# A change to a kernel

A Trainium2 kernel in raw Bass. Each change is traced through the code before it is run; then its result is given, and at the end why.

## The inputs

From the reference program:

~~~python
D_MODEL = 1024
BATCH = 1
SEQ = 512
DEPTH = 1
CHUNK = 64
SGU_BLOCK = 128
D_A = 1024
A_GROUPS = 8
A_GROUP_DIM = D_A // A_GROUPS
D_B = 1024
POOL_WINDOWS = (2, 4, 8, 16)
B_GROUPS = len(POOL_WINDOWS)
B_GROUP_DIM = D_B // B_GROUPS
D_C = 1024
CONV_WIDTH = 3
N_BRANCH = 3
SPLIT_SIZES = (D_A, D_A, D_A, D_B, D_B, D_C, D_C, D_C, D_C, N_BRANCH * D_MODEL)
N_IN = sum(SPLIT_SIZES)
SPLIT_OFFSETS = tuple(int(o) for o in np.cumsum(SPLIT_SIZES)[:-1])
RMS_EPS = 1e-6
LN_EPS = 1e-5
DEPTH_2 = 2
N_EVEN = (DEPTH_2 + 1) // 2
N_ODD = DEPTH_2 // 2
EPS = 1e-6
W_A = 1024
S5_GROUP = 16
S5_GROUPS = W_A // S5_GROUP
S5_STATE = 64
S5_DT_MIN = 1e-3
S5_DT_MAX = 1e-1
W_B = 1024
CONV_K = 31
EV_INNER = W_A + W_B
EV_IN = 2 * W_A + 3 * W_B
GLA_HEADS = 4
GLA_DV = 2048
GLA_DK = GLA_DV // 2
GLA_HK = GLA_DK // GLA_HEADS
GLA_HV = GLA_DV // GLA_HEADS
GLA_LOWRANK = 16
GLA_TAU = 16.0
GLA_CHUNK = 64
OD_IN = 2 * GLA_DK + 2 * GLA_DV + GLA_LOWRANK
_drawn_inputs = setup_inputs
def setup_inputs(seed=0):
    out = dict(first_inputs(seed))
    for name, value in second_inputs(seed + 1).items():
        if name != "x":
            out[name + "_2"] = value
    return out
def setup_inputs(seed=0):
    import zlib
    import numpy as np
    out = dict(_drawn_inputs(seed))
    spreads = {}
    factors = {'sgu_ln_g': 4.017,
     'sgu_ln_b': 8.0,
     'sgu_b': 3.22,
     'pool_b': 8.0,
     'conv_b': 8.0,
     's5_lambda_re_2': 200.0,
     's5_b_glu_2': 8.0,
     'conv_ln_b_2': 3.204,
     's5_lambda_im_2': 28.376,
     's5_log_dt_2': 30.528,
     's5_b_re_2': 38.88,
     's5_b_im_2': 39.656,
     's5_c_re_2': 39.024,
     's5_c_im_2': 38.84}
    for name, (base, spread) in spreads.items():
        noise = np.random.default_rng([zlib.crc32(name.encode()), seed]).standard_normal(out[name].shape)
        drawn = base * np.exp(spread * noise) if base else spread * noise
        out[name] = __import__('jax').numpy.asarray(drawn.astype(out[name].dtype))
    for name, factor in factors.items():
        out[name] = (out[name] * factor).astype(out[name].dtype)
    return out
~~~

## The kernel

This version passes the check below. Parts that the changes do not touch are left out, as marked.

~~~python
from contextlib import ExitStack
import numpy as np
import concourse.bass as bass
from concourse import mybir
F32 = mybir.dt.float32
F32R = mybir.dt.float32r
U32 = mybir.dt.uint32
ALU = mybir.AluOpType
ACT = mybir.ActivationFunctionType
P = 128
SEQ = 512
D = 1024
KT = D // P
TT = SEQ // P
NC = 512
# ... lines 16 to 24 left out
S5_GROUP = 16
SEG, SEG_CH = 8, 16
T4 = 4
NCH = SEQ // T4
FB = 4
PAIRS = D // (2 * S5_GROUP)
# ... lines 31 to 48 left out
def _add(name, chunks=0, side=0, a=0, d=0, lo=None):
    JOBS.append((name, chunks, side, a, d, lo))
def _section(name, a=0, d=0, chunks=4):
    for u in range(2):
        _add(f"{name}.{u}", chunks, 0, a, d)
# ... lines 54 to 65 left out
for _i in range(2):
    _add(f"sgu.{_i}", side=1, d=4)
for _i in range(2):
# ... lines 69 to 72 left out
for _i in range(2):
# ... lines 74 to 78 left out
_section("g2", a=4)
_section("c_b", d=4)
_section("c_z", a=4)
_section("w_c", d=4)
_section("w_out", d=4)
_add("u_t.0", side=4, lo=("h", 20))
_add("u_t.1", side=4, lo=("h", 24))
_add("b_vg.0", 4, 0, 4)
_add("b_vg.1", 4, 0, 4)
_section("a_in", a=4)
for _u in range(2):
    _add(f"s5_t.{_u}", side=1, a=4)
for _i in range(4):
    _add(f"s5_z.{_i}", side=1, a=4)
# ... lines 93 to 103 stand in the diff
_add("ev_a.1", 4, 0, 4)
_section("pw", d=4)
_section("ev_b", d=4)
_add("regroup")
_add("u2_t.0", side=4, lo=("h", 44))
_add("u2_t.1", side=4, lo=("h", 48))
_add("lr", a=1)
# ... lines 111 to 115 left out
def used_after(name):
    return _sum(1, NAMES.index(name) + 1)
def side_after(name, k=0):
    i = NAMES.index(name)
    return _sum(2, i) + (k if k else JOBS[i][2])
def act_after(name, k=0):
    i = NAMES.index(name)
    return _sum(3, i) + (k if k else JOBS[i][3])
# ... lines 124 to 126 left out
UNITS = [j[0] for j in JOBS if j[1]]
N_STATIC = _sum(1, len(JOBS))
PAIRED = {chunks_before(f"b_vg.{i}") + q for i in range(4) for q in range(4)}
def transfers(n, since=0):
    return sum(2 if m in PAIRED else 1 for m in range(n % RING, n + 1, RING) if m >= since)
# ... lines 132 to 138 stand in the diff
HSEQ_ACT, HSEQ_DVE = 6, 12
def out_at(last):
    return QK_AT if last else QK_AT + 4
def head_base(h):
    return h * HEAD_CHUNKS + (N_STATIC + 4)
def loaded(h, at, last=False):
    before = 16 * transfers(N_STATIC - RING) + 32
    return h * 80 + before + {V_AT: 16, R_AT: 32, QK_AT: 48 if last else 64, QK_AT + 4: 80}[at]
W_IN = {n: i * D for i, n in enumerate(
    ["a_u", "a_v", "a_z", "b_p", "b_z", "c_h", "c_b", "c_c", "c_z", "g0", "g1", "g2"])}
EV_IN = {n: i * D for i, n in enumerate(["a_in", "a_z2", "b_val", "b_gate", "b_z2"])}
# ... lines 150 to 156 left out
    def wait(self, n=None):
        self.eng.wait_ge(self.sem, self.base + (self.n if n is None else n))
def three_branch_s5_gla_kernel(nc, a, out):
    ctx = ExitStack()
    with ctx:
# ... lines 162 to 175 left out
        def put(name, where, shape, dt=F32, skip=0):
            return nc.alloc_sbuf_tensor_at(name, [P, *shape], dt, offset=at[where] + skip, align_bytes=4)
# ... lines 178 to 180 left out
        HH = put("HH", "HH", [KT, SEQ], F32R)
        HL = put("HL", "HL", [KT, SEQ], F32R)
        YH = put("YH", "YH", [KT, SEQ], F32R)
        YL = put("YL", "YL", [KT, SEQ], F32R)
# ... lines 185 to 189 left out
        CH = put("CH", "R1", [KT, PPAD + SEQ])
        U = put("U", "R2", [KT, SEQ])
        X = put("X", "R3", [TT, D])
        WIN = put("WIN", "R3", [3, PPAD + SEQ])
# ... lines 194 to 205 left out
        GRE = put("GRE", "YH", [PAIRS, 5, S5_GROUP])
        GNI = put("GNI", "YH", [PAIRS, 5, S5_GROUP], skip=10240)
        TM = put("TM", "YH", [PAIRS, 64], skip=20480)
# ... lines 209 to 214 left out
        DT2 = put("DT2", "R3", [PAIRS, 64], skip=4096)
        LS = put("LS", "R6", [20, PAIRS], skip=1536)
        LAM = put("LAM", "LAM", [3, PAIRS])
        DCOL = put("DCOL", "SMALL", [PAIRS])
# ... lines 219 to 221 left out
        ST1 = put("ST1", "SMALL", [2, PAIRS])
        ST2 = put("ST2", "PRM", [2, PAIRS])
        STAT = put("STAT", "SMALL", [4, 4], skip=272)
        BNA = put("BNA", "SMALL", [4, 2], skip=336)
        EPS = put("EPS", "SMALL", [2], skip=368)
        BNS = put("BNS", "R6", [TT, 2, 6])
        CP = put("CP", "R1", [KT, CPAD + SEQ])
# ... lines 229 to 236 stand in the diff
        BZ = put("BZ", "R5", [KT, SEQ])
        XN2 = put("XN2", "R5", [TT, D])
        MU = put("MU", "R6", [SEQ])
        RS = put("RS", "R6", [SEQ])
        ONES = put("ONES", "R6", [P], skip=2048)
        GLUV = put("GLUV", "R6", [2, NC], skip=4096)
        GATEV = put("GATEV", "R4", [2, NC])
        SQ = put("SQ", "R3", [KT, SEQ])
        TAB = put("TAB", "R6", [2, PAIRS, SEG_CH])
        LAM64 = put("LAM64", "R6", [3, PAIRS], skip=4096)
        Q0 = put("Q0", "R6", [2, PAIRS, SEG_CH // 2], skip=4608)
        SEGV = put("SEGV", "R5", [2, 2, PAIRS, SEG])
# ... lines 249 to 255 stand in the diff
        BC = put("BC", "R1", [2, SEQ], skip=8192)
        ET = put("ET", "R1", [2, SEQ], skip=12288)
        LWR = put("LWR", "R4", [KT, LOWRANK], skip=8192)
        LWH = put("LWH", "R4", [KT, P], F32R)
# ... lines 260 to 265 left out
        YG2 = put("YG2", "R5", [TT, D])
        JUNK2 = put("JUNK2", "YL", [2, NC])
        V2 = put("V2", "R5", [TT, HV])
        RR = put("RR", "R5", [4, SEQ], skip=8192)
        ATS = put("ATS", "R6", [TT, P])
        CMASK = put("CMASK", "R6", [P], skip=2048)
        SMASK = put("SMASK", "R6", [2 * SEQ], skip=2560)
        GU = put("GU", "R6", [HK], skip=6656)
# ... lines 274 to 279 left out
        ON = put("ON", "YL", [TT, HV], skip=8192)
        KX = put("KX", "YL", [2, SEQ], skip=8192)
        QX = put("QX", "YL", [2, SEQ], skip=12288)
        PS = ctx.enter_context(nc.psum_tensor("PS", [P, 8, NC], F32))
# ... lines 284 to 291 stand in the diff
        w_neg, w_summed = sem("w_neg"), [sem(f"w_summed{i}") for i in range(RING)]
        banks_act, banks_dve, side_done = sem("banks_act"), sem("banks_dve"), sem("side_done")
        act_seq, dve_seq, pool_seq = sem("act_seq"), sem("dve_seq"), sem("pool_seq")
        h_hi, h_lo, y_hi, y_lo = sem("h_hi"), sem("h_lo"), sem("y_hi"), sem("y_lo")
        prm_in, lam_in, c_in, b_in, sg_in, ln_in, lam_wide, bs_in = (sem(n) for n in (
            "prm_in", "lam_in", "c_in", "b_in", "sg_in", "ln_in", "lam_wide", "bs_in"))
        pw_in, x_again, frow_in, wt_in, vt_in, t6_in, x1_out, x1_in, prow0_in = (sem(n) for n in (
            "pw_in", "x_again", "frow_in", "wt_in", "vt_in", "t6_in", "x1_out", "x1_in", "prow0_in"))
        s5_out, zeros_out = sem("s5_out"), sem("zeros_out")
# ... lines 301 to 317 left out
        powers, carried, fixed = sem("powers"), sem("carried"), sem("fixed")
# ... lines 319 to 337 left out
        def col(name, kt, n=1):
# ... lines 339 to 359 left out
        def _(sp):
# ... lines 361 to 366 left out
            for name, n in rows:
                src = a[name][0] if name == "conv_w" else a[name]
                sp.dma_start(PR[r0:r0 + 8 * n, 0, :], src.rearrange("k (r p) -> (k r) p", p=P)).then_inc(prm_in, 16)
                r0 += 8 * n
            sp.dma_start(PR[r0:r0 + 4, 0, :], a["gla_norm_g_2"].rearrange("o (r p) -> (o r) p", p=P)).then_inc(prm_in, 16)
# ... lines 372 to 381 stand in the diff
                    sp.wait_ge(w_neg, n - RING - SUM_FROM + 1)
                elif n >= RING:
                    sp.wait_ge(w_lo, n - RING + 1)
                if n in PAIRED:
                    for b in range(2):
                        sp.dma_start(WR[:, slot, :, 256 * b:256 * b + 256],
                                     src[:, D * b:D * b + 256].rearrange("(k p) n -> p k n", p=P)).then_inc(w_loaded[slot], 16)
                    return
                sp.dma_start(WR[:, slot, :, :], src.rearrange("(k p) n -> p k n", p=P)).then_inc(w_loaded[slot], 16)
            def c_tables():
                for i, name in enumerate(("s5_c_re_2", "s5_c_im_2", "s5_c_re_2")):
                    sp.dma_start(CRAW[:, :, i, :], a[name][0].rearrange("(t x) p n -> (x p) t n", x=8)).then_inc(c_in, 16)
            def unit(name, src, col0, cols=NC):
# ... lines 395 to 398 left out
            def section(name, src, col0, rows=D):
                n0 = chunks_before(name + ".0")
                per = rows // (2 * P)
                if n0 < RING or summed(n0 + 4) or summed(n0 - 4):
                    for u in range(2):
                        if u and n0 < RING:
                            c_tables()
                        for q in range(per):
                            chunk(n0 + u * per + q, src[q * 2 * P:(q + 1) * 2 * P, col0 + u * NC:col0 + (u + 1) * NC])
                    return
                with sp.Fori(0, 2) as u:
                    for q in range(per):
                        slot = q % RING
                        sp.wait_ge(w_lo, u * per + (n0 + q - RING + 1))
                        sp.dma_start(WR[:, slot, :, :],
                                     src[q * 2 * P:(q + 1) * 2 * P, bass.ds(u * NC + col0, NC)]
                                     .rearrange("(k p) n -> p k n", p=P)).then_inc(w_loaded[slot], 16)
            w_in, ev_in = a["w_in"][0], a["ev_w_in_2"][0]
# ... lines 417 to 423 stand in the diff
                                 TMP[rows, 0, 0:64].unsqueeze(1).to_broadcast([64, PAIRS, 64])).then_inc(zeros_out, 16)
# ... lines 425 to 432 stand in the diff
                for b in range(2):
                    for g in range(2):
                        half = slice(64 * g, 64 * g + 64)
                        sp.dma_start(d_wt[half, ri, :, half].rearrange("p (r b) n -> p b r n", b=2)[:, b],
# ... lines 437 to 443 stand in the diff
            section("w_a", a["w_branch_a"][0], 0)
            section("b_z", w_in, W_IN["b_z"])
            section("g1", w_in, W_IN["g1"])
            sp.wait_ge(d_ready, 4)
            sp.wait_ge(s5_out, 16 * S5_OUT)
            sp.dma_start(X[:, :, :], x_d).then_inc(x_again, 16)
            section("c_h", w_in, W_IN["c_h"])
            sp.wait_ge(side_done, side_after("pool.1"))
# ... lines 452 to 456 left out
            section("w_out", a["w_out"][0], 0)
            vg_unit(0)
            sp.wait_ge(x1_done, 4)
            sp.dma_start(tokens(d_x1), X[:, :, :]).then_inc(x1_out, 16)
# ... lines 461 to 467 stand in the diff
            section("a_in", ev_in, EV_IN["a_in"])
# ... lines 469 to 488 stand in the diff
            unit("pw.0", a["conv_w_pw_2"][0], 0)
            sp.wait_ge(sq_used, KT)
            sp.dma_start(X1[:, :, :], tokens(d_x1)).then_inc(x1_in, 16)
            sp.wait_ge(banks_dve, dve_after("y_t.1"))
            sp.dma_start(LWR[:, :, :], a["od_w_in_2"][0][:, 6 * D:6 * D + LOWRANK].rearrange("(k p) n -> p k n", p=P)).then_inc(lw_in, 16)
            unit("pw.1", a["conv_w_pw_2"][0], NC)
            section("ev_b", ev_out[D:2 * D, :], 0)
            sp.wait_ge(weights_used, used_after("pw.1"))
            sp.dma_start(PROW0[:, :], a["norm_post_2"][0:1, :].broadcast_to([P, D])).then_inc(prow0_in, 16)
            od_in, od_out = a["od_w_in_2"][0], a["od_w_out_2"][0]
            def head_chunk(n, j, pieces):
# ... lines 500 to 503 left out
                for c0, width, src in pieces:
                    sp.dma_start(WR[:, j % RING, :, c0:c0 + width],
                                 src.rearrange("(k p) n -> p k n", p=P)).then_inc(w_loaded[j % RING], 16)
# ... lines 507 to 540 left out
        def _(pool):
# ... lines 542 to 579 left out
            pool.wait_ge(banks_act, act_after("params"))
# ... lines 581 to 645 left out
            pool.wait_ge(banks_act, act_after("c_t"))
# ... lines 647 to 659 left out
            pool.tensor_tensor(TM[:, :, :], TM[:, :, :], DT2[:, :, :], ALU.add).then_inc(pool_t, 1)
            pool.wait_ge(side_done, side_after("w_t.1"))
            for ri in range(2):
                pool.tensor_copy(WST[:, ri, :, 0:T4 - 1, :],
                                 WST[:, ri, :, T4 - 1:T4, :].to_broadcast([P, PAIRS, T4 - 1, S5_GROUP])).then_inc(pool_rep, 1)
            pool.wait_ge(side_done, side_after("sgu.1"))
            pool.memset(CH[:, :, 0:PPAD], 0.0).then_inc(pads, 1)
            pool.wait_ge(s5_out, 16 * S5_OUT)
# ... lines 668 to 670 left out
            pool.wait_ge(weights_used, used_after("w_c.1"))
            pool.memset(S[:, :, :, 0:1], 0.0).then_inc(states, 1)
# ... lines 673 to 731 left out
        def _(act):
# ... lines 733 to 738 left out
            def split(count=4):
                for n in range(state["chunk"], min(state["chunk"] + count, N_STATIC)):
                    act.wait_ge(w_loaded[n % RING], 16 * transfers(n))
                    if n >= RING:
                        act.wait_ge(weights_used, n - RING + 1)
                    act.activation(WH[:, n % RING, :, :], WR[:, n % RING, :, :], ACT.Copy).then_inc(w_hi, 1)
                    if summed(n):
                        act.activation(WL[:, n % RING, :, :], WR[:, n % RING, :, :], ACT.Copy, scale=-1.0).then_inc(w_neg, 1)
                state["chunk"] = min(state["chunk"] + count, N_STATIC)
# ... lines 748 to 753 left out
            def turned(job, kt0, vec):
                for m in range(4):
                    act.wait_ge(side_done, side_after(job, m + 1))
                    act.activation(HH[:, kt0 + m, :], bank(job, m), ACT.Copy, scale=col(vec, kt0 + m)).then_inc(h_hi, 1)
            def hsplit(n, j0, count, value):
                for j in range(j0, j0 + count):
                    act.wait_ge(w_loaded[j % RING], value)
                    act.wait_ge(weights_used, n + (j - RING + 1))
                    act.activation(WH[:, j % RING, :, :], WR[:, j % RING, :, :], ACT.Copy).then_inc(w_hi, 1)
            def evac(job, outs, func, waits=None, inc=banks_act, **kw):
                act.wait_ge(weights_used if job in UNITS else side_done,
                            used_after(job) if job in UNITS else side_after(job))
                for m, o in enumerate(outs):
                    if waits:
                        waits(m)
                    extra = {k: v(m) for k, v in kw.items()}
                    src = bank(job, m)
                    if job.startswith("a_z2"):
                        src = src.rearrange("p (c t) -> p c t", t=T4)
                    act.activation(o, src, func, **extra).then_inc(inc, 1)
# ... lines 774 to 776 left out
            def via_tmp(job, func, to=TMP, banks=range(4), **kw):
                act.wait_ge(weights_used, used_after(job))
                for m in banks:
# ... lines 780 to 782 left out
                    act.activation(to[:, state["hi"] % 2, :], bank(job, m), func, **extra).then_inc(banks_act, 1)
                    state["hi"] += 1
            def y_halves(ready, count, src, kts):
                for kt in kts:
                    act.wait_ge(ready, count(kt))
                    act.activation(YH[:, kt, :], src(kt), ACT.Copy).then_inc(y_hi, 1)
# ... lines 789 to 793 left out
            act.wait_ge(side_done, side_after("params"))
            for i, n in enumerate((116, 128, 120)):
                act.activation(PRM[:, 128 * i:128 * i + n], bank("params", i)[:, 0:n], ACT.Copy).then_inc(banks_act, 1)
            act.activation(LS[:, 0:3, :].rearrange("p i r -> p (i r)"), bank("params", 3)[:, 0:96], ACT.Copy).then_inc(banks_act, 1)
            act.activation(DCOL[:, :], bank("params", 3)[:, 96:P], ACT.Copy).then_inc(banks_act, 1)
            act.wait_ge(banks_act, act_after("params"))
# ... lines 800 to 813 left out
            def v_free(m):
                act.wait_ge(side_done, side_after("h_t.1"))
            split()
            evac("a_v.0", [V[:, m, 0:NC] for m in range(4)], ACT.Gelu_apprx_tanh, waits=v_free)
            split()
            evac("a_v.1", [V[:, m, NC:D] for m in range(4)], ACT.Gelu_apprx_tanh)
            act.wait_ge(side_done, side_after("c_t"))
            for i, (lags, sign) in enumerate(((GRE, 1.0), (GNI, -1.0))):
                for m in range(2):
                    for g in range(2):
                        half = slice(64 * g, 64 * g + 64)
                        src = bank("c_t", 2 * (i ^ g) + m).rearrange("p (r g q) -> p r g q", g=2, q=S5_GROUP)
                        act.activation(lags[half, 16 * m:16 * m + 16, 0, :], src[half, :, g, :], ACT.Copy, scale=sign).then_inc(banks_act, 1)
            split()
            evac("a_u.0", [U[:, m, :] for m in range(4)], ACT.Gelu_apprx_tanh)
            split()
            evac("a_u.1", [U[:, 4 + m, :] for m in range(4)], ACT.Gelu_apprx_tanh)
            act.wait_ge(v_std, 4)
            act.activation(STAT[:, 2, :], BNA[:, :, 1], ACT.Sqrt, bias=EPS[:, 1:2]).then_inc(v_std, 1)
            split(2)
            act.wait_ge(pool_t, 1)
            act.wait_ge(side_done, side_after("sgu_t"))
            for m in range(2):
# ... lines 837 to 843 stand in the diff
            def wts_out(i):
                act.wait_ge(side_done, side_after(f"w_t.{i}"))
                for m in range(2):
                    act.activation(WTS[:, 0, 8 * i + 4 * m:8 * i + 4 * m + 4, :].rearrange("p r n -> p (r n)"),
                                   bank(f"w_t.{i}", m), ACT.Copy).then_inc(banks_act, 1)
# ... lines 849 to 851 left out
            evac("g0.0", [G[:, m, :] for m in range(4)], ACT.Sigmoid)
            wts_out(1)
            split()
            evac("g0.1", [G[:, 4 + m, :] for m in range(4)], ACT.Sigmoid)
            for i in range(2):
                act.wait_ge(side_done, side_after(f"k.{i}"))
                if i:
                    act.wait_ge(lagged, 1)
                for m in range(4):
                    half, r0 = slice(64 * (m % 2), 64 * (m % 2) + 64), 8 * (m // 2)
                    act.activation(KS[half, r0:r0 + 8, :, :], bank(f"k.{i}", m)[half, :].rearrange("p (r l q) -> p r l q", r=8, l=T4),
                                   ACT.Copy).then_inc(banks_act, 1)
            act.wait_ge(s5_out, 16 * S5_OUT)
# ... lines 865 to 877 left out
            act.wait_ge(weights_used, used_after("w_a.1"))
# ... lines 879 to 901 left out
            act.wait_ge(weights_used, used_after("w_b.1"))
# ... lines 903 to 909 left out
            act.wait_ge(weights_used, used_after("c_z.1"))
            for u in range(2):
                for kt in range(4 * u, 4 * u + 4):
                    act.wait_ge(m_acc, 8 + kt + 1)
                    act.activation(HH[:, kt, :], M[:, kt, :], ACT.Copy).then_inc(h_hi, 1)
                split()
            load_sqrt()
            act.wait_ge(h_lo, 16)
# ... lines 918 to 933 left out
            for u in range(2):
                split()
                act.wait_ge(weights_used, used_after(f"a_in.{u}"))
                if u == 0:
                    act.wait_ge(tmp_free, 20)
                for j in range(T4):
                    act.activation(AS[:, u, :, j, :], bank(f"a_in.{u}", j).rearrange("p (g q) -> p g q", q=S5_GROUP),
                                   ACT.Copy).then_inc(banks_act, 1)
# ... lines 942 to 944 left out
            for i in range(4):
                act.wait_ge(side_done, side_after(f"s5_z.{i}"))
                for m in range(4):
                    r0 = 8 * i + 4 * (m % 2)
                    act.activation(S[:, m // 2, r0:r0 + 4, 1:NCH],
                                   bank(f"s5_z.{i}", m).rearrange("p (r c) -> p r c", c=NCH)[:, :, 0:NCH - 1],
                                   ACT.Copy).then_inc(banks_act, 1)
# ... lines 952 to 956 left out
            act.wait_ge(tmp_free, 24)
            evac("a_z2.0", [chunked(AZ[:, m, :]) for m in range(4)], ACT.Silu)
            split()
            evac("a_z2.1", [chunked(AZ[:, 4 + m, :]) for m in range(4)], ACT.Silu)
# ... lines 961 to 981 stand in the diff
                    act.activation(chunked(HH[:, kt, :], True), YA[:, kt, :].rearrange("p (t c) -> p t c", t=T4), ACT.Copy).then_inc(h_hi, 1)
            split()
            via_tmp("glu.0", ACT.Sigmoid, GLUV, bias=lambda m: col("b_glu", m))
            ya_halves(range(4))
            split()
            via_tmp("glu.1", ACT.Sigmoid, GLUV, bias=lambda m: col("b_glu", 4 + m))
            ya_halves(range(4, 8))
            split()
            act.wait_ge(h_lo, 32)
            evac("ev_a.0", [YO[:, m, 0:NC] for m in range(4)], ACT.Copy)
# ... lines 992 to 998 left out
            act.activation(RS[:, :], bank("moments", 1), ACT.Sqrt, bias=EPS[:, 0:1]).then_inc(banks_act, 1)
# ... lines 1000 to 1014 left out
            for u in range(2):
                if u:
                    split()
                for m in range(4):
                    kt = 4 * u + m
                    act.wait_ge(banks_dve, dve_after(f"pw.{u}", m + 1))
                    act.activation(HH[:, kt, :], BZ[:, kt, :], ACT.Copy).then_inc(h_hi, 1)
            split()
            load_sqrt()
            act.wait_ge(h_lo, 40)
# ... lines 1025 to 1042 left out
            act.activation(LR[0:LOWRANK, :], PS[0:LOWRANK, 0, :], ACT.Copy).then_inc(banks_act, 1)
            A, B = [PS[:, m, :] for m in range(4)], [PS[:, 4 + m, :] for m in range(4)]
            def qk_out(n, banks):
                act.wait_ge(weights_used, n)
# ... lines 1047 to 1050 left out
            def head(h, last):
# ... lines 1052 to 1073 left out
                act.wait_ge(weights_used, n + 4)
# ... lines 1075 to 1078 left out
                act.wait_ge(weights_used, n + 8)
                for m in range(4):
                    act.activation(RR[:, m, :], B[m], ACT.Silu).then_inc(r_copied, 1)
# ... lines 1082 to 1116 left out
        def _(dve):
            seq = Order(dve, dve_seq)
            state = {"chunk": 0, "via": 0}
            def split(count=4):
                for n in range(state["chunk"], min(state["chunk"] + count, N_STATIC)):
                    if summed(n):
                        continue
                    s = n % RING
                    dve.wait_ge(w_hi, n + 1)
                    dve.tensor_tensor(WL[:, s, :, :], WR[:, s, :, :], WH[:, s, :, :].bitcast(F32),
                                      ALU.subtract).then_inc(w_lo, SUM_TO - SUM_FROM + 1 if n == SUM_TO else 1)
                state["chunk"] = min(state["chunk"] + count, N_STATIC)
            def done(job):
                dve.wait_ge(weights_used if job in UNITS else side_done,
                            used_after(job) if job in UNITS else side_after(job))
            def tile_done(job, t, n0):
                if t < TT - 1:
                    dve.wait_ge(tiles_done, n0 + t + 1)
                else:
                    dve.wait_ge(weights_used, used_after(job))
# ... lines 1137 to 1139 left out
            def turned(job, kt0, vec, version):
                for m in range(4):
                    kt = kt0 + m
                    dve.wait_ge(h_hi, 8 * version + kt + 1)
                    dve.scalar_tensor_tensor(HL[:, kt, :], bank(job, m), col(vec, kt), HH[:, kt, :].bitcast(F32),
                                             ALU.mult, ALU.subtract).then_inc(h_lo, 1)
# ... lines 1146 to 1151 left out
            def y_low(version, src, kts):
                for kt in kts:
                    dve.wait_ge(y_hi, 8 * version + kt + 1)
                    dve.tensor_tensor(YL[:, kt, :], src(kt), YH[:, kt, :].bitcast(F32), ALU.subtract).then_inc(y_lo, 1)
            def h_low(version, src, kts):
                for kt in kts:
                    dve.wait_ge(h_hi, 8 * version + kt + 1)
                    dve.tensor_tensor(HL[:, kt, :], src(kt), HH[:, kt, :].bitcast(F32), ALU.subtract).then_inc(h_lo, 1)
            def ya_low(kts):
                for kt in kts:
                    dve.wait_ge(h_hi, 24 + kt + 1)
                    dve.tensor_tensor(HL[:, kt, :].rearrange("p (c t) -> p c t", t=T4), chunked(YA[:, kt, :]),
                                      HH[:, kt, :].rearrange("p (c t) -> p c t", t=T4).bitcast(F32), ALU.subtract).then_inc(h_lo, 1)
            def times_tmp(dsts, src=TMP):
                for i, (job, m, d) in enumerate(dsts):
                    dve.wait_ge(banks_act, act_after(job, m + 1))
                    dve.tensor_tensor(d, d, src[:, state["via"] % 2, :], ALU.mult).then_inc(tmp_free, 1)
# ... lines 1169 to 1175 left out
            dve.wait_ge(banks_act, act_after("params"))
# ... lines 1177 to 1185 left out
            for t in range(TT):
                dve.wait_ge(banks_act, act_after("a_v.1", t + 1))
# ... lines 1188 to 1232 left out
            for i in range(2):
                dve.wait_ge(banks_act, act_after(f"k.{i}"))
# ... lines 1235 to 1251 left out
            def windows(k):
                w = POOL_WINDOWS[k]
                for kt in (2 * k, 2 * k + 1):
                    dve.wait_ge(banks_act, act_after(f"b_p.{kt // 4}", kt % 4 + 1))
                    src, step = CH[:, kt, :], 1
                    slot = 0
                    while step < w:
                        seq.inc(dve.tensor_tensor(WIN[:, slot, PPAD:], src[:, PPAD:], src[:, PPAD - step:PPAD - step + SEQ], ALU.add))
                        src, slot, step = WIN[:, slot, :], slot ^ 1, 2 * step
# ... lines 1261 to 1284 left out
            for i in range(2):
                done(f"pool.{i}")
                for m in range(4):
# ... lines 1288 to 1293 left out
                    if m == 0:
                        dve.wait_ge(banks_act, act_after(f"b_z.{i}"))
# ... lines 1296 to 1314 left out
            dve.wait_ge(banks_act, act_after("g1.1"))
# ... lines 1316 to 1319 left out
            for u in range(2):
                split()
                done(f"c_c.{u}")
                dve.wait_ge(banks_act, act_after(f"c_h.{u}"))
# ... lines 1324 to 1326 left out
                dve.wait_ge(side_done, side_after("pool.1"))
# ... lines 1328 to 1353 left out
            dve.wait_ge(banks_act, act_after("g2.1"))
# ... lines 1355 to 1361 left out
            for t in range(TT):
                dve.tensor_tensor(X[:, t, 0:NC], bank("w_out.0", t), X[:, t, 0:NC], ALU.add).then_inc(banks_dve, 1)
# ... lines 1364 to 1369 left out
            for t in range(TT):
                tile_done("w_out.1", t, 0)
                dve.tensor_tensor(X[:, t, NC:D], bank("w_out.1", t), X[:, t, NC:D], ALU.add).then_inc(banks_dve, 1)
# ... lines 1373 to 1393 left out
            def recurrence():
# ... lines 1395 to 1398 left out
                dve.wait_ge(banks_act, act_after("s5_z.3"))
# ... lines 1400 to 1436 left out
                for b in range(FIX_BLOCKS):
                    for q in range(2):
                        made = []
                        for ri in range(2):
                            fix, into, by, end, op = correction(b, ri, q, ri)
                            seq.wait(used[ri])
                            made.append(seq.inc(dve.tensor_tensor(fix, by, end, ALU.mult)))
                            yield 0.59
                        for ri in range(2):
                            fix, into, by, end, op = correction(b, ri, q, ri)
                            seq.wait(made[ri])
                            used[ri] = seq.inc(dve.tensor_tensor(into, into, fix, op))
                            yield 0.59
                    if b % 4 == 3:
                        seq.wait(used[1])
                        dve.memset(BNA[:, 0, 0:1], 0.0).then_inc(fixed, 1)
            def convolve(n):
                for kt, k, s in todo[conv["i"]:conv["i"] + n]:
                    w = PRM[:, 8 * (VEC_CONV + k) + kt:8 * (VEC_CONV + k) + kt + 1]
                    if k == 0:
                        dve.wait_ge(tmp_free, 18 + 2 * (kt // 2))
                        if kt >= 2:
                            dve.wait_ge(conv_done, kt - 1)
                        conv[s] = seq.inc(dve.tensor_scalar(TMP[:, s, :], CP[:, kt, 0:SEQ], w, col("conv_b_2", kt), ALU.mult, ALU.add))
                    else:
                        seq.wait(conv[s])
                        last = k == CONV_K - 1
                        o = dve.scalar_tensor_tensor(CP[:, kt, CPAD:] if last else TMP[:, s, :], CP[:, kt, k:k + SEQ], w,
                                                     TMP[:, s, :], ALU.mult, ALU.add)
                        if last:
                            o.then_inc(conv_done, 1)
                        else:
                            conv[s] = seq.inc(o)
                    conv["i"] += 1
# ... lines 1471 to 1474 left out
            convolve(28)
            gate_value(1)
            convolve(92)
            s5 = recurrence()
            recur(s5, 21.0)
            gate_value(2)
            recur(s5, 21.0)
# ... lines 1482 to 1489 stand in the diff
                    dve.tensor_tensor(YL[:, kt, :], bank(f"y_t.{i}", m), YH[:, kt, :].bitcast(F32), ALU.subtract).then_inc(y_lo, 1)
                    dve.tensor_tensor(YA[:, kt, :], bank(f"y_t.{i}", m), AZ[:, kt, :], ALU.mult).then_inc(banks_dve, 1)
                    convolve(i)
            dve.memset(ONES[:, :], 1.0 / D).then_inc(ones_in, 1)
            seq.wait()
            convolve(20)
            for u in range(2):
                if u:
                    convolve(2)
                    ya_low(range(4))
                    convolve(14)
                dve.wait_ge(banks_dve, dve_after(f"y_t.{u}"))
# ... lines 1502 to 1512 left out
            dve.wait_ge(banks_act, act_after("moments"))
# ... lines 1514 to 1521 left out
            for u in range(2):
# ... lines 1523 to 1525 left out
                if u == 0:
                    dve.wait_ge(banks_act, act_after("b_z2.1"))
# ... lines 1528 to 1533 left out
            dve.wait_ge(banks_dve, dve_after("y_t.1"))
            dve.memset(LWH[:, :, :].bitcast(F32), 0.0).then_inc(lw_zero, 1)
            dve.memset(LWL[:, :, :].bitcast(F32), 0.0).then_inc(lw_zero, 1)
            dve.wait_ge(banks_act, act_after("ev_a.1"))
            done("ev_b.0")
            for t in range(TT):
                dve.tensor_tensor(YO[:, t, 0:NC], bank("ev_b.0", t), YO[:, t, 0:NC], ALU.add).then_inc(banks_dve, 1)
# ... lines 1541 to 1547 left out
            for t in range(TT):
                tile_done("ev_b.1", t, TT - 1)
                dve.tensor_tensor(YO[:, t, NC:D], bank("ev_b.1", t), YO[:, t, NC:D], ALU.add).then_inc(banks_dve, 1)
# ... lines 1551 to 1572 left out
            def head(h, last):
# ... lines 1574 to 1661 left out
                for u in range(0 if last else 2):
                    if u:
                        hsplit(n, HEAD_CHUNKS + V_AT, 2)
                    dve.wait_ge(weights_used, n + (out_at(last) + 2 * (u + 1)))
# ... lines 1666 to 1696 left out
        def _(pe):
            state = {"n": 0}
            def free(name):
                i = NAMES.index(name)
                if i < 2:
                    return
                prev = JOBS[i - 2]
                if _sum(3, i - 1):
                    pe.wait_ge(banks_act, _sum(3, i - 1))
                if _sum(4, i - 1):
                    pe.wait_ge(banks_dve, _sum(4, i - 1))
                if prev[5]:
                    pe.wait_ge(h_lo if prev[5][0] == "h" else y_lo, prev[5][1])
            def free_bank(name, m):
                i = NAMES.index(name)
                if i < 2:
                    return
                a, d = JOBS[i - 2][3:5]
                if (a, d) == (4, 0):
                    pe.wait_ge(banks_act, _sum(3, i - 2) + m + 1)
                elif (a, d) == (0, 4):
                    pe.wait_ge(banks_dve, _sum(4, i - 2) + m + 1)
                elif m == 0:
                    free(name)
# ... lines 1721 to 1726 left out
            def unit(n0, out_banks, acts, kt_ready, rows, tok=None, slot0=0, per=4, chunks=None, bank_ready=None,
                     by_tile=False):
                if by_tile:
                    for m in range(4):
                        for q in range(4):
# ... lines 1732 to 1740 left out
                            if m == 3:
                                mm.then_inc(weights_used, 1)
# ... lines 1743 to 1745 left out
                for q in chunks or range(per):
# ... lines 1747 to 1761 left out
                    mm.then_inc(weights_used, 1)
# ... lines 1763 to 1768 left out
            def ready(s, version):
                return lambda kt: pe.wait_ge(s, 8 * version + min(kt, 7) + 1)
            H, Y = acts_of(HH, HL), acts_of(YH, YL)
            def section(name, acts, r, rows=False, tok=tile, per=4, units=(0, 1), by_tile=False):
                for u in units:
                    job = f"{name}.{u}"
                    if by_tile:
                        free(job)
                    unit(chunks_before(job), [bank(job, m) for m in range(4)], acts, r if u == 0 else (lambda kt: None),
                         rows, tok, per=per, by_tile=by_tile and u == 1,
                         bank_ready=None if by_tile else (lambda m: free_bank(job, m)))
            def turn(job, srcs):
                for m, four in enumerate(srcs):
                    free_bank(job, m)
                    for t, (src, wait) in enumerate(four):
                        if wait:
                            wait()
                        mm = pe.transpose(bank(job, m)[:, t * P:(t + 1) * P], src, ident[:, :])
                    mm.then_inc(side_done, 1)
            def turn_tokens(job, x, s, tok=tile):
                for i in range(2):
                    free(f"{job}.{i}")
                for t in range(TT):
                    pe.wait_ge(s, t + 1)
                    for kt in range(KT):
                        mm = pe.transpose(tok(bank(f"{job}.{kt // 4}", kt % 4), t), x[:, t, kt * P:(kt + 1) * P],
                                          ident[:, :])
                        if t == TT - 1:
                            mm.then_inc(side_done, 1)
# ... lines 1798 to 1803 left out
            pe.transpose(bank("params", 3)[:, 0:P], PRL[:, :], ident[:, :]).then_inc(side_done, 1)
# ... lines 1805 to 1812 left out
            mm.then_inc(side_done, 1)
# ... lines 1814 to 1818 left out
            mm.then_inc(side_done, 1)
            section("a_z", H, ready(h_lo, 0))
            def w_t(i):
# ... lines 1822 to 1827 left out
                mm.then_inc(side_done, 1)
# ... lines 1829 to 1834 left out
            pe.wait_ge(banks_act, act_after("sgu_t"))
            for i in range(2):
# ... lines 1837 to 1842 left out
                mm.then_inc(side_done, 1)
            pe.wait_ge(pool_g, 1)
            pe.wait_ge(pool_rep, 2)
            for i in range(2):
                for m in range(4):
                    free_bank(f"k.{i}", m)
                    for r in range(8):
                        oc, g = 2 * i + m // 2, m % 2
                        pr, half = 8 * oc + r, slice(64 * g, 64 * g + 64)
# ... lines 1852 to 1856 left out
                mm.then_inc(side_done, 1)
# ... lines 1858 to 1861 left out
            for i in range(2):
# ... lines 1863 to 1870 left out
                mm.then_inc(side_done, 1)
# ... lines 1872 to 1883 left out
            for u in range(2):
                pe.wait_ge(banks_act, act_after(f"a_in.{u}"))
                free(f"s5_t.{u}")
                for m in range(4):
                    for r in range(4):
                        pr = 4 * m + r
                        mm = pe.transpose(bank(f"s5_t.{u}", m)[:, r * P:(r + 1) * P],
                                          AS[:, u, 2 * pr:2 * pr + 2, :, :].rearrange("c g j q -> c (g j q)"), ident[:, :])
                mm.then_inc(side_done, 1)
            pe.wait_ge(wt_in, 32)
            for i in range(4):
                free(f"s5_z.{i}")
                pe.wait_ge(banks_act, act_after("s5_t.0" if i < 2 else "s5_t.1"))
                for m in range(4):
                    for r in range(4):
                        pr = 8 * i + 4 * (m % 2) + r
                        mm = pe.matmul(bank(f"s5_z.{i}", m)[:, r * P:(r + 1) * P], WT[m // 2][:, pr, :], UT[:, pr, :],
                                       start=True, stop=True)
# ... lines 1902 to 1925 stand in the diff
                    pe.wait_ge(conv_done, kt + 1)
                    mm = pe.matmul(bank("moments", 0), ONES[:, :], CP[:, kt, CPAD:], start=(kt == 0), stop=(kt == KT - 1))
                if kts[-1] == KT - 1:
                    mm.then_inc(side_done, 1)
            def ev_a(u, chunks):
                unit(chunks_before(f"ev_a.{u}"), [bank(f"ev_a.{u}", m) for m in range(4)], H,
                     ready(h_lo, 3) if u == 0 else (lambda kt: None), True, tile, chunks=chunks,
                     bank_ready=lambda m: free_bank(f"ev_a.{u}", m))
            ev_a(0, (0, 1, 2, 3))
            pe.wait_ge(ones_in, 1)
            free("moments")
# ... lines 1937 to 1950 left out
            unit(N_STATIC, B, H, ready(h_lo, 5), False, chunks=(0, 1, 2),
                 bank_ready=lambda m: pe.wait_ge(h_lo, 40 + m + 1))
            pe.wait_ge(lw_lo, 1)
            pe.wait_ge(h_lo, 48)
# ... lines 1955 to 1959 left out
            unit(N_STATIC, B, H, nowait, False, chunks=(3,))
            pe.wait_ge(banks_act, act_after("lr"))
# ... lines 1962 to 1978 left out
            def head(h, last):
# ... lines 1980 to 1987 left out
                unit(n + V_AT, A, H, nowait, True, tile, bank_ready=lambda m: pe.wait_ge(y2_add, h * 8 + (4 + m + 1)))
                pe.wait_ge(g_read, h * 2 + 2)
                unit(n + R_AT, B, H, nowait, False)
# ... lines 1991 to 2028 left out
                if not last:
                    pe.wait_ge(st_done, h * HST + HST)
                    unit(n + QK_AT, B, H, nowait, False, chunks=(0, 1))
# ... lines 2032 to 2036 left out
                if not last:
                    unit(n + QK_AT, B, H, nowait, False, chunks=(2, 3))
# ... lines 2039 to 2066 left out
~~~

## The check

Each version is built for the chip and then run in the instruction-level simulator with its race detector on. The run must end, and the outputs must be finite and agree with the reference within bounds. A version can fail by a data race, a semaphore race, a deadlock, NaN or inf, wrong values, a read of memory that it has not written, or a refusal by the build. The simulator fills memory that was never written with NaN and refuses most reads of bytes that still belong to an earlier tile.

## Change 1, to the kernel above

~~~diff
--- before.py
+++ after.py
@@ -93,11 +93,12 @@
 _add("b_vg.2", 4, 0, 4)
 _add("b_vg.3", 4, 0, 4)
 _section("a_z2", a=4)
-_section("b_z2", a=4)
+_add("b_z2.0", 4, 0, 4)
 for _i in range(2):
     _add(f"s5_y.{_i}", side=4, a=4)
-for _i in range(2):
-    _add(f"y_t.{_i}", side=4, d=4)
+_add("y_t.0", side=4, d=4)
+_add("b_z2.1", 4, 0, 4)
+_add("y_t.1", side=4, d=4)
 _section("glu", a=4)
 _add("ev_a.0", 4, 0, 4)
 _add("moments", side=1, a=1, d=1)
@@ -132,7 +133,7 @@
 SUM_FROM, SUM_TO = chunks_before("a_in.0"), chunks_before("ev_b.0")
 def summed(n):
     return isinstance(n, int) and SUM_FROM <= n < SUM_TO
-S5_OUT = 14
+S5_OUT = 11
 HEAD_CHUNKS = 16
 V_AT, R_AT, QK_AT = 0, 4, 8
 HST = 5
@@ -229,8 +230,8 @@
         UT = put("UT", "R2", [PAIRS, NCH])
         YA = put("YA", "R2", [KT, SEQ])
         WT = [put("WT_re", "R3", [PAIRS, P]), put("WT_im", "R5", [PAIRS, P])]
-        VT = [put("VT_0", "R3", [2, PAIRS // 2, P]), put("VT_1", "HL", [2, PAIRS // 2, P])]
-        T6 = [put("T6_0", "R5", [PAIRS // 2, P], skip=8192), put("T6_1", "HH", [PAIRS // 2, P])]
+        VT = put("VT", "R3", [2, 2, PAIRS // 2, 64])
+        T6 = put("T6", "R5", [PAIRS, 64], skip=8192)
         X1 = put("X1", "R3", [TT, D])
         AS = put("AS", "R4", [2, 32, T4, S5_GROUP])
         AZ = put("AZ", "R4", [KT, SEQ])
@@ -249,7 +250,7 @@
         FIX = put("FIX", "R6", [2, FB, SEG - 1, SEG_CH - 1], skip=4608)
         PROW0 = put("PROW0", "YL", [D])
         S = put("S", "YH", [2, PAIRS, NCH])
-        YT = put("YT", "R3", [T4, D])
+        YT = [put("YT_0", "R6", [T4, NC]), put("YT_1", "R3", [T4, NC])]
         YO = put("YO", "R2", [TT, D])
         YO2 = put("YO2", "R2", [TT, D])
         QK = put("QK", "R1", [4, SEQ])
@@ -284,8 +285,8 @@
         def bank(name, m):
             return PS[:, 4 * (NAMES.index(name) % 2) + m, :]
         d_wt = nc.dram_tensor("d_wt", [P, 2, PAIRS, P], F32, kind="Internal").ap()
-        d_g = nc.dram_tensor("d_g", [P, 2, PAIRS, P], F32, kind="Internal").ap()
-        d_tm = nc.dram_tensor("d_tm", [P, PAIRS, P], F32, kind="Internal").ap()
+        d_g = nc.dram_tensor("d_g", [P, 2, PAIRS, 64], F32, kind="Internal").ap()
+        d_tm = nc.dram_tensor("d_tm", [P, PAIRS, 64], F32, kind="Internal").ap()
         d_x1 = nc.dram_tensor("d_x1", [SEQ, D], F32, kind="Internal").ap()
         w_loaded = [sem(f"w_loaded{i}") for i in range(RING)]
         w_hi, w_lo, weights_used = sem("w_hi"), sem("w_lo"), sem("weights_used")
@@ -372,10 +373,6 @@
             taps = a["conv_w_2"][0].rearrange("k (r p) -> (k r) p", p=P)
             sp.dma_start(PR[:, 1, :], taps[0:P, :]).then_inc(prm_in, 16)
             sp.dma_start(PR[0:8 * CONV_K - P, 2, :], taps[P:8 * CONV_K, :]).then_inc(prm_in, 16)
-            def halves_out(dst, src, which):
-                for g in range(2):
-                    half = slice(64 * g, 64 * g + 64)
-                    sp.dma_start(dst[half, :, half], src(half)).then_inc(which, 16)
             def chunk(n, src, first=False):
                 slot = n % RING
                 if summed(n - RING):
@@ -417,7 +414,7 @@
             section("a_v", w_in, W_IN["a_v"])
             section("a_u", w_in, W_IN["a_u"])
             sp.wait_ge(zeroed, 1)
-            for m in (d_wt[:, 0], d_wt[:, 1], d_g[:, 0], d_g[:, 1], d_tm):
+            for m in (d_wt[:, 0], d_wt[:, 1]):
                 for g in range(2):
                     rows, cols = slice(64 * g, 64 * g + 64), slice(64 - 64 * g, P - 64 * g)
                     sp.dma_start(m[rows, :, cols],
@@ -425,8 +422,8 @@
             section("a_z", w_in, W_IN["a_z"])
             section("g0", w_in, W_IN["g0"])
             sp.wait_ge(pool_g, 1)
-            halves_out(d_g[:, 0], lambda h: GRE[h, :, 1:5, :].rearrange("p r t q -> p r (t q)"), s5_out)
-            halves_out(d_g[:, 1], lambda h: GNI[h, :, 1:5, :].rearrange("p r t q -> p r (t q)"), s5_out)
+            for ri, lags in enumerate((GRE, GNI)):
+                sp.dma_start(d_g[:, ri], lags[:, :, 1:5, :].rearrange("p r t q -> p r (t q)")).then_inc(s5_out, 16)
             sp.wait_ge(banks_act, act_after("w_t.1"))
             sp.wait_ge(banks_dve, dve_after("w_t.1"))
             for ri in range(2):
@@ -437,7 +434,7 @@
                                      WTS[64 * b:64 * b + 64, ri, :, half]).then_inc(s5_out, 16)
             section("b_p", w_in, W_IN["b_p"])
             sp.wait_ge(lagged, 2)
-            halves_out(d_tm, lambda h: TM[h, :, :], s5_out)
+            sp.dma_start(d_tm, TM[:, :, :]).then_inc(s5_out, 16)
             sp.wait_ge(side_done, side_after("sgu.1"))
             sp.wait_ge(ya_ready, 8)
             sp.dma_start(PW[:, :, :, :], a["pool_w"][0].rearrange("g (k p) d -> p g k d", p=P)).then_inc(pw_in, 16)
@@ -461,7 +458,7 @@
             vg_unit(1)
             sp.wait_ge(x1_out, 16)
             sp.wait_ge(xn1, 4)
-            sp.wait_ge(zeros_out, 16 * 10)
+            sp.wait_ge(zeros_out, 16 * 4)
             sp.wait_ge(m_acc, 16)
             for ri in range(2):
                 sp.dma_start(WT[ri][:, :, :].rearrange("p r n -> p (r n)"), d_wt[:, ri].rearrange("p r n -> p (r n)")).then_inc(wt_in, 16)
@@ -469,20 +466,12 @@
             vg_unit(2)
             vg_unit(3)
             sp.wait_ge(side_done, side_after("s5_z.3"))
-            def vt_in_half(i):
-                sp.dma_start(VT[i][:, :, :, :].rearrange("p r g n -> p r (g n)"),
-                             d_g[:, :, 16 * i:16 * i + 16, :].rearrange("p r g n -> p r (g n)")).then_inc(vt_in, 16)
-            def t6_in_half(i):
-                sp.dma_start(T6[i][:, :, :].rearrange("p g n -> p (g n)"),
-                             d_tm[:, 16 * i:16 * i + 16, :].rearrange("p g n -> p (g n)")).then_inc(t6_in, 16)
-            vt_in_half(0)
-            t6_in_half(0)
+            for i in range(2):
+                sp.dma_start(VT[:, i, :, :, :], d_g[:, :, 16 * i:16 * i + 16, :]).then_inc(vt_in, 16)
+            sp.dma_start(T6[:, :, :].rearrange("p r n -> p (r n)"), d_tm.rearrange("p r n -> p (r n)")).then_inc(t6_in, 16)
             section("a_z2", ev_in, EV_IN["a_z2"])
             section("b_z2", ev_in, EV_IN["b_z2"])
             unit("glu.0", a["s5_w_glu_2"][0], 0)
-            sp.wait_ge(weights_used, used_after("b_z2.1"))
-            vt_in_half(1)
-            t6_in_half(1)
             unit("glu.1", a["s5_w_glu_2"][0], NC)
             ev_out = a["ev_w_out_2"][0]
             section("ev_a", ev_out[0:D, :], 0)
@@ -837,7 +826,7 @@
                 act.activation(SGWT[:, 4 * m:4 * m + 4, :], bank("sgu_t", m).rearrange("p (g i) -> p g i", g=4),
                                ACT.Copy).then_inc(banks_act, 1)
             split(2)
-            act.wait_ge(zeros_out, 16 * 10)
+            act.wait_ge(zeros_out, 16 * 4)
             via_tmp("a_z.0", ACT.Silu)
             split()
             via_tmp("a_z.1", ACT.Silu)
@@ -961,21 +950,21 @@
             split()
             act.wait_ge(carried, 1)
             evac("b_z2.0", [BZ[:, m, :] for m in range(4)], ACT.Silu)
-            split()
-            for m in range(4):
-                act.wait_ge(side_done, side_after("s5_y.0", m + 1))
-                act.activation(BZ[:, 4 + m, :], bank("b_z2.1", m), ACT.Silu).then_inc(banks_act, 1)
+            act.wait_ge(fixed, 2)
             for i in range(2):
                 for m in range(4):
-                    act.wait_ge(side_done, side_after(f"s5_y.{i}", m + 1) if i else side_after("s5_y.0"))
-                    kt = 4 * i + m
-                    dst = YT[:, :, kt * P:(kt + 1) * P].rearrange("c t (x q) -> c x t q", q=S5_GROUP)
-                    act.activation(dst, bank(f"s5_y.{i}", m).rearrange("p (x t q) -> p x t q", x=8, t=T4),
+                    act.wait_ge(side_done, side_after(f"s5_y.{i}", m - m % 2 + 2))
+                    dst = YT[i][:, :, :].rearrange("c t (r g q) -> c r g t q", g=2, q=S5_GROUP)[:, 4 * m - 4 * (m % 2):4 * m - 4 * (m % 2) + 8, m % 2]
+                    act.activation(dst, bank(f"s5_y.{i}", m).rearrange("p (r t q) -> p r t q", r=8, t=T4),
                                    ACT.Gelu_apprx_tanh).then_inc(banks_act, 1)
-            for i in range(2):
+            def y_out(i):
                 for m in range(4):
                     act.wait_ge(side_done, side_after(f"y_t.{i}", m + 1))
                     act.activation(YH[:, 4 * i + m, :], bank(f"y_t.{i}", m), ACT.Copy).then_inc(y_hi, 1)
+            y_out(0)
+            split()
+            evac("b_z2.1", [BZ[:, 4 + m, :] for m in range(4)], ACT.Silu)
+            y_out(1)
             def ya_halves(kts):
                 for kt in kts:
                     act.wait_ge(tmp_free, 24 + kt + 1)
@@ -1482,8 +1471,10 @@
             gate_value(3)
             for _ in s5:
                 pass
-            convolve(58)
+            convolve(24)
             for i in range(2):
+                if i:
+                    convolve(26)
                 for m in range(4):
                     kt = 4 * i + m
                     dve.wait_ge(y_hi, 24 + kt + 1)
@@ -1902,24 +1893,30 @@
                 mm.then_inc(side_done, 1)
             section("b_vg", H, ready(h_lo, 2), units=(2, 3))
             section("a_z2", H, ready(h_lo, 2))
-            section("b_z2", H, ready(h_lo, 2))
+            section("b_z2", H, ready(h_lo, 2), units=(0,))
+            pe.wait_ge(t6_in, 16)
+            pe.wait_ge(vt_in, 32)
             for i in range(2):
-                free(f"s5_y.{i}")
                 pe.wait_ge(fixed, i + 1)
-                pe.wait_ge(t6_in, 16 * (i + 1))
-                pe.wait_ge(vt_in, 16 * (i + 1))
+                for m in range(4):
+                    free_bank(f"s5_y.{i}", m)
                 for r in range(PAIRS // 2):
                     pr = 16 * i + r
-                    o = bank(f"s5_y.{i}", r // 4)[:, (r % 4) * P:(r % 4 + 1) * P]
-                    pe.matmul(o, UT[:, pr, :], T6[i][:, r, :], start=True, stop=False)
-                    pe.matmul(o, S[:, 0, pr, :], VT[i][:, 0, r, :], start=False, stop=False)
-                    mm = pe.matmul(o, S[:, 1, pr, :], VT[i][:, 1, r, :], start=False, stop=True)
-                    if r % 4 == 3:
-                        mm.then_inc(side_done, 1)
-            for i in range(2):
-                turn(f"y_t.{i}", [[(YT[:, t, (4 * i + m) * P:(4 * i + m + 1) * P],
-                                    lambda m=m: pe.wait_ge(banks_act, act_after(f"s5_y.{i}", m + 1))) for t in range(T4)]
+                    for g in range(2):
+                        half = slice(64 * g, 64 * g + 64)
+                        o = bank(f"s5_y.{i}", 2 * (r // 8) + g)[:, (r % 8) * 64:(r % 8) * 64 + 64]
+                        pe.matmul(o, UT[half, pr, :], T6[half, pr, :], start=True, stop=False)
+                        pe.matmul(o, S[half, 0, pr, :], VT[half, i, 0, r, :], start=False, stop=False)
+                        mm = pe.matmul(o, S[half, 1, pr, :], VT[half, i, 1, r, :], start=False, stop=True)
+                        if r % 8 == 7:
+                            mm.then_inc(side_done, 1)
+            def y_t(i):
+                turn(f"y_t.{i}", [[(YT[i][:, t, m * P:(m + 1) * P],
+                                    lambda m=m: pe.wait_ge(banks_act, act_after(f"s5_y.{i}", m - m % 2 + 2))) for t in range(T4)]
                                   for m in range(4)])
+            y_t(0)
+            section("b_z2", H, lambda kt: None, units=(1,))
+            y_t(1)
             section("glu", Y, ready(y_lo, 3))
             def mean(kts):
                 for kt in kts:
~~~

### Trace

1. The hunks in order.
 - JOBS: new order b_z2.0, s5_y.0, s5_y.1, y_t.0, b_z2.1, y_t.1, glu. This moves bank parities and sums.
 - S5_OUT goes from 14 to 11.
 - VT becomes one R3 tile and T6 one R5 tile; the HL and HH copies go.
 - YT splits into YT_0 (R6) and YT_1 (R3).
 - d_g and d_tm shrink to 64 columns; halves_out goes; zero fills cover only d_wt, with waits of 16*4.
 - SP reloads lose the b_z2.1 wait.
 - ACT gains `fixed` 2, new evacuation patterns and y_out, and b_z2.1 moves.
 - DVE: convolve(58) becomes 24 and 26.
 - PE: half-row matmuls, y_t(0), b_z2.1, y_t(1).

2. DMA counts. s5_out gets two d_g transfers, 2*2*2 = 8 d_wt transfers and one d_tm transfer. That is 11, which equals S5_OUT. zeros_out gets 2 matrices * 2 halves = 4, and both printed waits say 16*4. vt_in gets 32 from two transfers, t6_in gets 16, and PE waits for exactly 32 and 16. All four counts agree, and each is a full total rather than a partial one.

3. Could the unzeroed DRAM be read? d_g is [P,2,32,64], and `d_g[:, ri]` receives lags 1:5 flattened to 64, so every element is written. d_tm is covered by TM [PAIRS,64]. SP has waited on `s5_out` at 16*S5_OUT before x_again, well before the reload. Nothing is left unwritten.

4. Bank parity. Let a_z2.0 have parity p. Then a_z2.1 is at !p, b_z2.0 p, s5_y.0 !p, s5_y.1 p, y_t.0 !p, b_z2.1 p, y_t.1 !p, glu.0 p, glu.1 !p. free_bank for s5_y.0 looks at a_z2.1 (4,0), s5_y.1 at b_z2.0 (4,0), y_t.0 at s5_y.0 (4,0), b_z2.1 at s5_y.1 (4,0), y_t.1 at y_t.0 (0,4), and glu.0 at b_z2.1 (4,0). Each takes a per-bank branch. For y_t.1, ACT also reads the y_t.0 bank, yet only banks_dve is awaited. DVE waits for y_hi 24+kt+1 before reading, then increments banks_dve on the second read, so both readers are covered.

5. Does the cumulative order hold? ACT increments banks_act as b_z2.0, s5_y.0, s5_y.1, b_z2.1, then glu. That is JOBS order, since y_t has a=0. side_done comes from PE as s5_y.0, s5_y.1, y_t.0, y_t.1, four each. weights_used keeps chunk order b_z2.0, b_z2.1, glu.0, and the SP stream has the same order.

6. Half-row matmuls, i=0. r=0,g=0 writes bank 0 columns 0:64 from partitions 0:64. r=0,g=1 writes bank 1 columns 0:64 from partitions 64:128. r=7 ends both banks with side_done 1 and 2. r=8 starts banks 2 and 3, and r=15 ends them. The Trainium skill's PSUM page says that two row tiles of one tiling mode writing one bank × quadrant at the same time collide. Here bank 2*(r//8)+g only ever receives row half g, so the two tiles never meet in a bank. The three matmuls of a group finish before the next start=True in that bank, so a cleared bit harms no open group. Both operands start at partition 0 or 64, and the output is [128,64].

7. Is the block algebra the same? UT partitions are (g j q), 64 per g. S partitions are 64 states per g, as the old block diagonal used. T6[half, pr, :] and VT[half, i, ri, r, :] hold what were the diagonal blocks, so dropping the zeros leaves the same sums. VT is declared [i, ri, pair, 64], and its load `VT[:, i]` from `d_g[:, :, 16*i:16*i+16]` has shape [P,2,16,64] on both sides.

8. Evacuation. m=0 takes r 0:8, g 0; m=1 takes 0:8, g 1; m=2 takes 4*2-0 = 8:16, g 0; m=3 takes 12-4 = 8:16, g 1. The channel is 32r+16g+q inside a 512 half, and destination and source are both [P,8,4,16]. The transpose of block m uses channels 128m..128m+127, which are r = 4m..4m+3. m=0 and 1 need banks 0 and 1 (wait of 2); m=2 and 3 need banks 2 and 3 (wait of 4). `m - m % 2 + 2` gives 2,2,4,4. ACT's side_done wait uses the same expression and is sufficient.

9. YT_0 in R6 covers bytes 0..8192, the end GLUV already reaches. It overlaps TAB (0..4096) and FIX (4608..7968). May DVE still be reading them? `act.wait_ge(fixed, 2)` precedes the first write, and the second memset of BNA follows `seq.wait(used[1])` on the last correction. ONES (2048..2560) is written by DVE after its y_t loop, which waits for y_hi 32. ACT reaches that only after side_done of y_t.1, so YT_0's reads are over. GLUV is written by ACT after y_out(1).

10. YT_1 in R3 covers 0..8192, over VT[i=0] (VT[i=1] is 8192..16384). Its first write follows side_done 2 of s5_y.1, and all i=0 matmuls precede that on PE. The TensorE page has matmuls completing in program order. VT is loaded after side_done of s5_z.3, so WT_re is finished.

11. T6 is at R5 8192..16384, exactly BZ[4..7]. b_z2.1 is evacuated after y_out(0), and ACT has already waited for side_done 4 of s5_y.1. BZ[0..3] ends at 8192, so b_z2.0 may be written earlier. UT against YA (R2) and S against YH: the YH writes in y_out(0) follow s5_y.1's completion, and the YA writes follow y_hi. HH and HL stay intact for b_z2.1; ya_halves writes HH only after its weights_used wait.

12. Cycles. PE y_t(0) needs ACT's s5_y evacuation, which needs `fixed` 2 from DVE; DVE's recurrence precedes its y_hi waits. ACT y_out(0) needs y_t(0). PE runs b_z2.1 on chunks already in the ring, ACT evacuates it, and y_t(1) waits on DVE's y_t.0 work, which needs only y_out(0). DVE's convolve(26) comes after y_t.0's increments. The split count between a_z2.1 and glu.0 is unchanged. No loop closes.

13. Convolution quota. 58 becomes 50, so eight steps move later. Would conv_done still reach 8? The total is 8*31 = 248 if todo holds every tap. The printed calls do not cover it even before, and lines 1502 to 1512 are left out. If a later call is exact rather than generous, the last taps would be missing and `pe.wait_ge(conv_done, kt + 1)` would hang. The printed code does not decide this.

14. Weighing. Counts, banks, aliases and the mapping all close. The riskiest new access is YT_0 over TAB and FIX, closed by `act.wait_ge(fixed, 2)`. What remains is the eight moved convolution steps, which could give a hang, and unseen readers of R6. The forecast is a pass.

Verdict before the run: it passes the check (chance of passing: 82 in 100).

### Result

The version passed the check. It also gave the right result on a Trainium2 chip.

## Why change 1 passed

A near version failed with a data race:

~~~text
RaceCondition: Single-core race (core 0)
WRITE(YT_124) without proper synchronization with prior op READ(VT_104) which is PE instruction #4478, but this WRITE is only synchronized with PE instructions through #4476.
Prior Instruction I-10596 :  PE Matmult out=[dt.float32@PS_set+3072:[[4096, 128], [1, 64]]] in=[dt.float32@VT_104_set+2560:[[4096, 64], [1, 64]], dt.float32@S_123_set+3072:[[8192, 64], [1, 128]]] start_tensor_calc=False stop_tensor_calc=False tile_size=(64, 128) tile_position=(0, 0) 
[cut]
~~~

From that version to this one:

~~~diff
--- before.py
+++ after.py
@@ -251,5 +251,5 @@
         PROW0 = put("PROW0", "YL", [D])
         S = put("S", "YH", [2, PAIRS, NCH])
-        YT = put("YT", "R3", [2, T4, NC])
+        YT = [put("YT_0", "R6", [T4, NC]), put("YT_1", "R3", [T4, NC])]
         YO = put("YO", "R2", [TT, D])
         YO2 = put("YO2", "R2", [TT, D])
@@ -951,8 +951,9 @@
             act.wait_ge(carried, 1)
             evac("b_z2.0", [BZ[:, m, :] for m in range(4)], ACT.Silu)
+            act.wait_ge(fixed, 2)
             for i in range(2):
                 for m in range(4):
-                    act.wait_ge(side_done, side_after(f"s5_y.{i}", m - m % 2 + 2) if i else side_after("s5_y.0"))
-                    dst = YT[:, i].rearrange("c t (r g q) -> c r g t q", g=2, q=S5_GROUP)[:, 4 * m - 4 * (m % 2):4 * m - 4 * (m % 2) + 8, m % 2]
+                    act.wait_ge(side_done, side_after(f"s5_y.{i}", m - m % 2 + 2))
+                    dst = YT[i][:, :, :].rearrange("c t (r g q) -> c r g t q", g=2, q=S5_GROUP)[:, 4 * m - 4 * (m % 2):4 * m - 4 * (m % 2) + 8, m % 2]
                     act.activation(dst, bank(f"s5_y.{i}", m).rearrange("p (r t q) -> p r t q", r=8, t=T4),
                                    ACT.Gelu_apprx_tanh).then_inc(banks_act, 1)
@@ -969,4 +970,5 @@
                     act.wait_ge(tmp_free, 24 + kt + 1)
                     act.activation(chunked(HH[:, kt, :], True), YA[:, kt, :].rearrange("p (t c) -> p t c", t=T4), ACT.Copy).then_inc(h_hi, 1)
+            split()
             via_tmp("glu.0", ACT.Sigmoid, GLUV, bias=lambda m: col("b_glu", m))
             ya_halves(range(4))
@@ -1910,5 +1912,5 @@
                             mm.then_inc(side_done, 1)
             def y_t(i):
-                turn(f"y_t.{i}", [[(YT[:, i, t, m * P:(m + 1) * P],
+                turn(f"y_t.{i}", [[(YT[i][:, t, m * P:(m + 1) * P],
                                     lambda m=m: pe.wait_ge(banks_act, act_after(f"s5_y.{i}", m - m % 2 + 2))) for t in range(T4)]
                                   for m in range(4)])
~~~

The easiest break is the Gelu output landing on `VT`, which PE is still reading. `VT` fills R3: `VT[:, 0]` is bytes 0 to 8192 and `VT[:, 1]` is 8192 to 16384.

In the near version `YT` was `[2, T4, NC]` in R3, so `YT[:, 1]` lay on `VT[:, 1]`. Its i = 1 evacuation waited only for `m - m % 2 + 2`, which is 2 at m = 0.

The message names PE instruction #4478. `VT_104_set+2560` is 2048 + 512, so i = 1, r = 8, ri = 0. `S_123_set+3072` is pair 24, and PS 3072 is bank 6. That is the first read of `VT` after the first two banks of s5_y.1 closed: #4476 closes the second of them, #4477 is the `UT` by `T6` matmul, and the write was ordered only through #4476.

Here `put("YT_1", "R3", [T4, NC])` covers only bytes 0 to 8192, the i = 0 half. All its readers precede the first side_done of s5_y.1 on PE. `YT_0` goes to R6, so the pair wait at i = 0 touches no `VT`. `act.wait_ge(fixed, 2)` orders that write after the recurrence's last corrections, which use R6. The diff also adds a `split()` before glu.0, which does not touch the bytes that the message reports. The rule comes from the code and the message: the wait must cover every reader of the bytes overwritten.

The trace in hindsight. The forecast was right. Step 10 decided it: it gives `YT_1` bytes 0 to 8192 over the i = 0 half of `VT`, and places all i = 0 matmuls before side_done 2 of s5_y.1. Step 9 closes the other half of the move, `YT_0` over `TAB` and `FIX`, with `fixed` 2; its end at 7968 recounts as 4608 + 3360. Step 13 rested on left-out lines: 58 against 24 + 26 leaves eight steps for later calls, and the passing run settles that `conv_done` reaches the counts PE waits for. Step 14's doubt about unseen R6 readers is settled for the simulator by the clean race check; the chip run gave the right result.

To carry over. When an evacuation wait is loosened from a whole job to a pair of banks and its output reuses the bytes of a matmul operand, list which matmuls still to come read exactly those bytes. Place each output half over an operand half whose last reader is already covered by that wait, or elsewhere behind a wait that covers the last users of those bytes, as `YT_0` in R6 behind `fixed` 2.
